# Middle modulation groups: PE transposes plus a ScalarE accumulated sum replace the selector matmul, with a quarter-bias table built on GpSimd

A Trainium2 kernel in raw Bass, reviewed for correctness before it was run.

## The reference

~~~python
import math
import jax, jax.numpy as jnp
from jax import lax
import numpy as np
D_MODEL = 1024
BATCH = 1
SEQ = 128
DEPTH = 1
DEC_BATCH = 1
DEC_SEQ = 512
PAST_LEN = 128
GRID_W = 64
N_HEADS = 8
N_KV_HEADS = 2
GROUP = N_HEADS // N_KV_HEADS
HEAD_DIM = 64
ATTN_WIDTH = N_HEADS * HEAD_DIM
KV_WIDTH = N_KV_HEADS * HEAD_DIM
WINDOW = 128
BLOCK = 128
ROPE_THETA = 10000.0
AXIS_DIM = HEAD_DIM // 2
AXIS_FREQS = AXIS_DIM // 2
CONV_CH = D_MODEL - ATTN_WIDTH
CONV_K = 31
CONV_PAD = CONV_K // 2
IN_WIDTH = ATTN_WIDTH + 2 * KV_WIDTH + 2 * CONV_CH
MIX_WIDTH = ATTN_WIDTH + CONV_CH
N_KEYS = 128
N_EXPERTS = N_KEYS * N_KEYS
PEER_HEADS = 8
PEER_QDIM = 256
PEER_HALF = PEER_QDIM // 2
PEER_TOPK = 16
PEER_TOKEN_BLOCK = 128
EPS = 1e-6
kernel_name = "hybrid_dit_swa_conformer_peer_step"
def rms_norm(x, g):
    xf = x.astype(jnp.float32)
    y = xf * lax.rsqrt(jnp.mean(xf * xf, axis=-1, keepdims=True) + EPS)
    return (y * g.astype(jnp.float32)).astype(x.dtype)
def layer_norm(x, g, b):
    xf = x.astype(jnp.float32)
    mu = jnp.mean(xf, axis=-1, keepdims=True)
    var = jnp.mean(jnp.square(xf - mu), axis=-1, keepdims=True)
    y = (xf - mu) * lax.rsqrt(var + EPS)
    return (y * g.astype(jnp.float32) + b.astype(jnp.float32)).astype(x.dtype)
def axial_rope_tables(seq_len):
    rows = seq_len // GRID_W
    row = jnp.repeat(jnp.arange(rows, dtype=jnp.float32), GRID_W)
    col = jnp.tile(jnp.arange(GRID_W, dtype=jnp.float32), rows)
    inv = ROPE_THETA ** (-jnp.arange(AXIS_FREQS, dtype=jnp.float32) / AXIS_FREQS)
    ang = jnp.concatenate([row[:, None] * inv, col[:, None] * inv], axis=-1)
    return jnp.cos(ang), jnp.sin(ang)
def apply_axial_rope(x, cos, sin):
    xf = x.astype(jnp.float32)
    c = cos[None, :, None, :]
    s = sin[None, :, None, :]
    def rot(t, cc, ss):
        t1, t2 = t[..., :AXIS_FREQS], t[..., AXIS_FREQS:]
        return jnp.concatenate([t1 * cc - t2 * ss, t2 * cc + t1 * ss], axis=-1)
    out = jnp.concatenate([
        rot(xf[..., :AXIS_DIM], c[..., :AXIS_FREQS], s[..., :AXIS_FREQS]),
        rot(xf[..., AXIS_DIM:], c[..., AXIS_FREQS:], s[..., AXIS_FREQS:])], axis=-1)
    return out.astype(x.dtype)
def modulation(cond, w_ada, b_ada):
    m = jax.nn.silu(cond) @ w_ada + b_ada
    return jnp.split(m, 6, axis=-1)
def project(h, w_in, q_norm, k_norm):
    B, S, _ = h.shape
    z = h @ w_in
    q = z[..., :ATTN_WIDTH].reshape(B, S, N_HEADS, HEAD_DIM)
    k = z[..., ATTN_WIDTH:ATTN_WIDTH + KV_WIDTH].reshape(B, S, N_KV_HEADS, HEAD_DIM)
    v = z[..., ATTN_WIDTH + KV_WIDTH:ATTN_WIDTH + 2 * KV_WIDTH].reshape(B, S, N_KV_HEADS, HEAD_DIM)
    u = z[..., ATTN_WIDTH + 2 * KV_WIDTH:]
    return rms_norm(q, q_norm), rms_norm(k, k_norm), v, u
def context_attention(q, k, v, sink):
    B, C = q.shape[:2]
    scale = 1.0 / math.sqrt(HEAD_DIM)
    qg = q.reshape(B, C, N_KV_HEADS, GROUP, HEAD_DIM)
    s = jnp.einsum('bqkgd,bckd->bkgqc', qg, k).astype(jnp.float32) * scale
    s_sink = jnp.broadcast_to(sink.astype(jnp.float32).reshape(1, N_KV_HEADS, GROUP, 1, 1), (B, N_KV_HEADS, GROUP, C, 1))
    p = jax.nn.softmax(jnp.concatenate([s_sink, s], axis=-1), axis=-1)[..., 1:].astype(v.dtype)
    o = jnp.einsum('bkgqc,bckd->bqkgd', p, v)
    return o.reshape(B, C, ATTN_WIDTH)
def latent_attention(q, k, v, k_ctx, v_ctx, sink):
    B, S = q.shape[:2]
    nb = S // BLOCK
    scale = 1.0 / math.sqrt(HEAD_DIM)
    qb = q.reshape(B, nb, BLOCK, N_KV_HEADS, GROUP, HEAD_DIM)
    pad = ((0, 0), (BLOCK, BLOCK), (0, 0), (0, 0))
    kp = jnp.pad(k, pad).reshape(B, nb + 2, BLOCK, N_KV_HEADS, HEAD_DIM)
    vp = jnp.pad(v, pad).reshape(B, nb + 2, BLOCK, N_KV_HEADS, HEAD_DIM)
    kw = jnp.concatenate([kp[:, :-2], kp[:, 1:-1], kp[:, 2:]], axis=2)
    vw = jnp.concatenate([vp[:, :-2], vp[:, 1:-1], vp[:, 2:]], axis=2)
    s_win = jnp.einsum('bnqkgd,bnjkd->bnkgqj', qb, kw).astype(jnp.float32) * scale
    a = jnp.arange(BLOCK)
    j = jnp.arange(3 * BLOCK)
    rel = j[None, :] - BLOCK - a[:, None]
    kpos = (jnp.arange(nb)[:, None] - 1) * BLOCK + j[None, :]
    valid = (jnp.abs(rel) <= WINDOW)[None] & ((kpos >= 0) & (kpos < S))[:, None, :]
    s_win = jnp.where(valid[None, :, None, None], s_win, -jnp.inf)
    s_ctx = jnp.einsum('bnqkgd,bckd->bnkgqc', qb, k_ctx).astype(jnp.float32) * scale
    s_sink = jnp.broadcast_to(sink.astype(jnp.float32).reshape(1, 1, N_KV_HEADS, GROUP, 1, 1),
                              (B, nb, N_KV_HEADS, GROUP, BLOCK, 1))
    p = jax.nn.softmax(jnp.concatenate([s_sink, s_win, s_ctx], axis=-1), axis=-1)
    p_win = p[..., 1:1 + 3 * BLOCK].astype(v.dtype)
    p_ctx = p[..., 1 + 3 * BLOCK:].astype(v.dtype)
    o = (jnp.einsum('bnkgqj,bnjkd->bnqkgd', p_win, vw)
         + jnp.einsum('bnkgqc,bckd->bnqkgd', p_ctx, v_ctx))
    return o.reshape(B, S, ATTN_WIDTH)
def conformer_conv(u, w_dw, b_dw, ln_g, ln_b, w_pw):
    x = u[..., :CONV_CH] * jax.nn.sigmoid(u[..., CONV_CH:])
    y = lax.conv_general_dilated(x, w_dw[:, None, :].astype(x.dtype), window_strides=(1,),
                                 padding=((CONV_PAD, CONV_PAD),),
                                 dimension_numbers=('NWC', 'WIO', 'NWC'),
                                 feature_group_count=CONV_CH) + b_dw
    y = jax.nn.silu(layer_norm(y, ln_g, ln_b))
    return y @ w_pw
def peer(h, w_q, sub_keys, u_tab, v_tab):
    B, S, D = h.shape
    T = B * S
    hf = h.reshape(T, D)
    q = (hf @ w_q).reshape(T, PEER_HEADS, 2, PEER_HALF)
    s1 = jnp.einsum('thd,hkd->thk', q[:, :, 0], sub_keys[:, 0])
    s2 = jnp.einsum('thd,hkd->thk', q[:, :, 1], sub_keys[:, 1])
    v1, i1 = lax.top_k(s1, PEER_TOPK)
    v2, i2 = lax.top_k(s2, PEER_TOPK)
    cand = (v1[..., :, None] + v2[..., None, :]).reshape(T, PEER_HEADS, PEER_TOPK * PEER_TOPK)
    sc, ci = lax.top_k(cand, PEER_TOPK)
    e = (jnp.take_along_axis(i1, ci // PEER_TOPK, axis=-1) * N_KEYS
         + jnp.take_along_axis(i2, ci % PEER_TOPK, axis=-1))
    g = jax.nn.softmax(sc.astype(jnp.float32), axis=-1).astype(h.dtype)
    nblk = T // PEER_TOKEN_BLOCK
    eb = e.reshape(nblk, PEER_TOKEN_BLOCK, PEER_HEADS * PEER_TOPK)
    gb = g.reshape(nblk, PEER_TOKEN_BLOCK, PEER_HEADS * PEER_TOPK)
    xb = hf.reshape(nblk, PEER_TOKEN_BLOCK, D)
    def block(args):
        xt, et, gt = args
        act = jnp.einsum('td,tkd->tk', xt, u_tab[et])
        return jnp.einsum('tk,tkd->td', jax.nn.gelu(act, approximate=False) * gt, v_tab[et])
    out = lax.map(block, (xb, eb, gb))
    return out.reshape(B, S, D)
def trunk_layer(x, cond, norm1, norm2, w_ada, b_ada, w_in, w_out, q_norm, k_norm, attn_sink,
                conv_dw, conv_dw_b, conv_ln_g, conv_ln_b, conv_pw, peer_wq, peer_keys, peer_u, peer_v,
                ctx_kv=None):
    sh1, sc1, g1, sh2, sc2, g2 = modulation(cond, w_ada, b_ada)
    h = rms_norm(x, norm1) * (1.0 + sc1) + sh1
    q, k, v, u = project(h, w_in, q_norm, k_norm)
    if ctx_kv is None:
        attn = context_attention(q, k, v, attn_sink)
        kv_out = (k, v)
    else:
        cos, sin = axial_rope_tables(x.shape[1])
        q = apply_axial_rope(q, cos, sin)
        k = apply_axial_rope(k, cos, sin)
        attn = latent_attention(q, k, v, ctx_kv[0], ctx_kv[1], attn_sink)
        kv_out = None
    conv = conformer_conv(u, conv_dw, conv_dw_b, conv_ln_g, conv_ln_b, conv_pw)
    x = x + g1 * (jnp.concatenate([attn, conv], axis=-1) @ w_out)
    h2 = rms_norm(x, norm2) * (1.0 + sc2) + sh2
    x = x + g2 * peer(h2, peer_wq, peer_keys, peer_u, peer_v)
    return x, kv_out
def setup_inputs(seed: int = 0) -> dict:
    key = jax.random.key(seed)
    ks = jax.random.split(key, 24)
    f = jnp.float32
    n = lambda k, shape, s: jax.random.normal(k, shape, f) * s
    return {
        "x_prompt": n(ks[0], (BATCH, SEQ, D_MODEL), 1.0),
        "x_sample": n(ks[1], (DEC_BATCH, DEC_SEQ, D_MODEL), 1.0),
        "cache_k": n(ks[2], (DEC_BATCH, DEPTH, PAST_LEN, N_KV_HEADS, HEAD_DIM), 1.0),
        "cache_v": n(ks[3], (DEC_BATCH, DEPTH, PAST_LEN, N_KV_HEADS, HEAD_DIM), 1.0),
        "c": n(ks[4], (DEC_BATCH, D_MODEL), 1.0),
        "c_ctx": n(ks[5], (D_MODEL,), 1.0),
        "norm1": 1.0 + n(ks[6], (DEPTH, D_MODEL), 0.01),
        "norm2": 1.0 + n(ks[7], (DEPTH, D_MODEL), 0.01),
        "w_ada": n(ks[8], (DEPTH, D_MODEL, 6 * D_MODEL), 0.5 * D_MODEL ** -0.5),
        "b_ada": n(ks[9], (DEPTH, 6 * D_MODEL), 0.02),
        "w_in": n(ks[10], (DEPTH, D_MODEL, IN_WIDTH), D_MODEL ** -0.5),
        "w_out": n(ks[11], (DEPTH, MIX_WIDTH, D_MODEL), MIX_WIDTH ** -0.5),
        "q_norm": 1.0 + n(ks[12], (DEPTH, HEAD_DIM), 0.01),
        "k_norm": 1.0 + n(ks[13], (DEPTH, HEAD_DIM), 0.01),
        "attn_sink": n(ks[14], (DEPTH, N_HEADS), 0.5),
        "conv_dw": n(ks[15], (DEPTH, CONV_K, CONV_CH), CONV_K ** -0.5),
        "conv_dw_b": n(ks[16], (DEPTH, CONV_CH), 0.02),
        "conv_ln_g": 1.0 + n(ks[17], (DEPTH, CONV_CH), 0.01),
        "conv_ln_b": n(ks[18], (DEPTH, CONV_CH), 0.02),
        "conv_pw": n(ks[19], (DEPTH, CONV_CH, CONV_CH), CONV_CH ** -0.5),
        "peer_wq": n(ks[20], (DEPTH, D_MODEL, PEER_HEADS * PEER_QDIM), D_MODEL ** -0.5),
        "peer_keys": n(ks[21], (DEPTH, PEER_HEADS, 2, N_KEYS, PEER_HALF), PEER_HALF ** -0.5),
        "peer_u": n(ks[22], (DEPTH, N_EXPERTS, D_MODEL), D_MODEL ** -0.5),
        "peer_v": n(ks[23], (DEPTH, N_EXPERTS, D_MODEL), 1.0),
    }
def reference(x_prompt, x_sample, cache_k, cache_v, c, c_ctx, norm1, norm2, w_ada, b_ada, w_in, w_out,
              q_norm, k_norm, attn_sink, conv_dw, conv_dw_b, conv_ln_g, conv_ln_b, conv_pw,
              peer_wq, peer_keys, peer_u, peer_v):
    cond_ctx = c_ctx.reshape(1, 1, D_MODEL)
    cond_lat = c[:, None, :]
    xp = x_prompt
    xs = x_sample
    new_ks = []
    new_vs = []
    for l in range(DEPTH):
        w = (norm1[l], norm2[l], w_ada[l], b_ada[l], w_in[l], w_out[l], q_norm[l], k_norm[l], attn_sink[l],
             conv_dw[l], conv_dw_b[l], conv_ln_g[l], conv_ln_b[l], conv_pw[l],
             peer_wq[l], peer_keys[l], peer_u[l], peer_v[l])
        xp, (k_c, v_c) = trunk_layer(xp, cond_ctx, *w)
        new_ks.append(k_c)
        new_vs.append(v_c)
        xs, _ = trunk_layer(xs, cond_lat, *w, ctx_kv=(cache_k[:, l], cache_v[:, l]))
    new_k = jnp.stack(new_ks, axis=1)
    new_v = jnp.stack(new_vs, axis=1)
    return (xp, xs, new_k, new_v)
_drawn_inputs = setup_inputs
def setup_inputs(seed=0):
    import zlib
    import numpy as np
    out = dict(_drawn_inputs(seed))
    spreads = {}
    factors = {'cache_k': 3.197,
     'cache_v': 11.356,
     'norm1': 5.718,
     'norm2': 11.131,
     'q_norm': 8.0,
     'k_norm': 5.518,
     'attn_sink': 8.0,
     'conv_dw_b': 4.348,
     'conv_ln_g': 36.58,
     'conv_ln_b': 17.754}
    for name, (base, spread) in spreads.items():
        noise = np.random.default_rng([zlib.crc32(name.encode()), seed]).standard_normal(out[name].shape)
        drawn = base * np.exp(spread * noise) if base else spread * noise
        out[name] = __import__('jax').numpy.asarray(drawn.astype(out[name].dtype))
    for name, factor in factors.items():
        out[name] = (out[name] * factor).astype(out[name].dtype)
    return out
~~~

## The kernel before

This version passed the check below.

Parts that the change does not touch are left out, as marked.

~~~python
from contextlib import ExitStack
import concourse.bass as bass
from concourse import mybir
F32 = mybir.dt.float32
F32R = mybir.dt.float32r
BF16 = mybir.dt.bfloat16
U32 = mybir.dt.uint32
ACT = mybir.ActivationFunctionType
ALU = mybir.AluOpType
AX_X = mybir.AxisListType.X
P = 128
D = 1024
DC = D // P
T_L, T_P = 512, 128
N = T_L + T_P
TILES = N // P
TP = TILES - 1
ORDER = (4, 3, 2, 1, 0)
N_GATHER = 2
N_DENSE = TILES - N_GATHER
ND = N_DENSE * P
HEADS, KV, HD = 8, 2, 64
QC = HEADS * HD // P
QK = QC + 1
CC = 4
TAPS, PAD = 31, 15
NY = T_L + PAD + T_P
YP = T_L + PAD
PH = 8
SB = 2 * PH
TOP = 16
SLOTS = PH * TOP
KEYS = 128
EPS = 1e-6
SCALE = HD ** -0.5
MASKED = -1e30
RUNS = [(0, 1, 16), (1, 1, 8), (2, 1, 5), (3, 1, 4), (4, 1, 3), (5, 3, 2), (8, 8, 1)]
CAND = sum(n * w for _, n, w in RUNS)
EARLY = TOP // 2
EARLY_RUNS = [(0, 1, 0, 8), (1, 1, 0, 4), (2, 2, 0, 2), (4, 4, 0, 1)]
LATE_RUNS = [(0, 1, 8, 16), (1, 1, 4, 8), (2, 1, 2, 5), (3, 1, 2, 4), (4, 1, 1, 3), (5, 3, 1, 2), (8, 8, 0, 1)]
ID_RUNS = EARLY_RUNS + LATE_RUNS
N_EARLY = sum(n * (w1 - w0) for _, n, w0, w1 in EARLY_RUNS)
# ... lines 44 to 49 left out
RING = 4
N_ADA1, N_IN, N_ADA2, N_PW, N_OUT, N_WQ, N_ADA3 = 16, 14, 24, 4, 8, 16, 8
S_PW, S_OUT, S_WQ, S_ADA3, S_END = 54, 58, 66, 82, 90
ADA_G = 4
N_MID = N_ADA2 // ADA_G
ADA_H = ADA_G // 2
N_HALF = N_ADA2 // ADA_H
GROUPS1 = N_ADA1 // ADA_G
ADA_SEQ = (0, 4, 8, 14)
IN_SEQ = (12, 13)
TURN_BANK = (7, 6, 7, 4)
N_LEAD = 18
IN_KINDS = [("a", 0), ("g", 0), ("a", 1), ("g", 1), ("k", 0), ("a", 2), ("g", 2), ("q", 1), ("q", 2), ("a", 3), ("g", 3), ("q", 3), ("q", 4), ("v", 0)]
PARTNER_RUNS = P // (HD // 4)
QK_BLOCK = [b for b, (kind, _) in enumerate(IN_KINDS) if kind in "kq"]
SUM_AFTER = {0: 5, 1: 8, 2: 9}
SPREAD_IN = {6: 0, 9: 1, 10: 2}
PARTNERS_BEHIND = {6: 0, 9: 1, 10: 2, 12: 3, 13: 4}
MID_HALVES = {b: (b - 1,) for b in range(1, N_HALF + 1)}
MID_COPY = {b: b // 2 - 1 for b in range(2, N_HALF + 1, 2)}
MID_TURN = {b: b // 2 - 1 for b in range(3, N_HALF + 2, 2)}
def in_block(b):
    return IN_SEQ[b] if b < 2 else N_LEAD + b - 2 + ADA_H * sum(len(MID_HALVES.get(a, ())) for a in range(b))
def in_done(b):
    return N_LEAD - 1 + b if b < 2 else in_block(b) + 1
def mid_bank(b):
    return 7 if b == N_IN - 1 else 6
def half_block(b, j):
    return (in_block(b) + 1 if b > 1 else N_LEAD) + ADA_H * j
V_NORM1, V_NORM2, V_BADA, V_COND, V_QG, V_KG, V_CW, V_CB, V_LG, V_LB, V_SINK = 0, 8, 16, 64, 80, 81, 82, 206, 210, 214, 218
V_END = V_SINK + HEADS
C_ID, C_SEL, C_MASK, C_IOTA, C_SUM, C_COS, C_SIN, C_AT = 0, 128, 130, 770, 898, 900, 1412, 1924
C_END = C_AT + CAND
COLS = 32
M_SH1, M_SC1, M_G1, M_SH2, M_SC2, M_G2 = (8 * i for i in range(6))
GSTEPS = SLOTS // 16
NUMBER_STEPS = 2 + len(ID_RUNS)
HEAD_STEPS = 2 * 5 * TILES + len(RUNS) + 5 * TILES + 2
TOP_STEPS = 2 * 5 * TILES + len(RUNS) + 4 * TILES
N_SUMMED = TILES - N_GATHER
GR = 4
GB = 16
JB = 8
STEPS = KEYS // JB
TG = 32
NG = ND // TG
QUAD = 4
GELU_AT = 84
FETCH_AT = (2, 3, 4, 5)
SLOT_BANK = (4, 5, 7)
# ... lines 100 to 112 left out
UNITS = attention_units()
N_UNITS = len(UNITS)
SQ_UNIT = 6
TAP_OPS = TAPS + 1
def build(nc, x_in, wblk, vecs, consts, kctx, vctx, keys, table, ublk, vtab, y_out, o_k, o_v):
    ctx = ExitStack()
    with ctx:
        def sb(name, shape, dt=F32):
            return ctx.enter_context(nc.sbuf_tensor(name, shape, dt))
        def sem(name):
            return ctx.enter_context(nc.semaphore(name))
        x = sb("x", [P, DC, N])
        vec = sb("vec", [P, V_END])
        con = sb("con", [P, C_END])
        ones = sb("ones", [P, P])
        mod = sb("mod", [P, 48, 2])
        gain = sb("gain", [P, 2, 2, DC])
        qshift = sb("qshift", [P, 2, 2])
        scond = sb("scond", [P, DC, COLS])
        idxu = sb("idxu", [P, TILES, SLOTS], U32)
        gw = sb("gw", [P, TILES, SLOTS])
        ef = sb("ef", [P, TILES, SLOTS])
        h2tok = sb("h2tok", [P, N_GATHER, D])
        bestf = sb("bestf", [P, TILES, 2, TOP])
        top = sb("top", [P, TILES, TOP])
        topi = sb("topi", [P, TILES, TOP], U32)
        topf = sb("topf", [P, TILES, TOP], BF16)
        den = sb("den", [P, TILES * PH])
        rr = sb("rr", [P, QK, KV * TILES])
        mx, nm, sd, rs, es, rd = (sb(n, [P, 3, 4]) for n in ("mx", "nm", "sd", "rs", "es", "rd"))
        warm = sb("warm", [P, 1])
        ixr = sb("ixr", [P, 2, 8], U32)
        av, ge, cf = (sb(n, [P, GB]) for n in ("av", "ge", "cf"))
        eT = sb("eT", [P, ND], U32)
        e1T, e2T, gT = (sb(n, [P, ND]) for n in ("e1T", "e2T", "gT"))
        slab = sb("slab", [P, 38400])
        def view(c0, *shape):
            n = 1
            for k in shape:
                n *= k
            flat = slab[:, c0:c0 + n]
            names = "abcd"[:len(shape)]
            if len(shape) == 1:
                return flat
            return flat.rearrange(f"p ({' '.join(names)}) -> p {' '.join(names)}", **dict(zip(names, shape)))
        h = view(0, DC, N)
        ring = view(5120, RING, DC, P)
        keyT = view(9216, SB, P)
        lead = [view(5120 + 1024 * j, DC, P) for j in range(12)] + [view(28016 + 1024 * j, DC, P) for j in range(2)] + [view(c0, DC, P) for c0 in (17408, 18432, 21872, 22896)]
        z = view(11264, QK, N)
        GLW = PAD + T_L + PAD + T_P + PAD
# ... lines 164 to 201 left out
        rows = view(11264, GR, 2 * D)
        gin = view(33792, 2, NG, QUAD * TG)
        wgt = view(36864, 4, ND)
        scaled_out = view(33792, 4 * N_DENSE, P)
        slab_at = nc.lookup_mloc(slab).addr
        def split(name, c0, shape):
            return nc.alloc_sbuf_tensor_at(name, shape, F32R, offset=slab_at + 4 * c0)
        whi, uhi, vhi = split("whi", 0, [P, 2, ND]), split("uhi", 768, [P, 2, DC, P]), split("vhi", 3072, [P, 2, D])
        ulo, vlo, wlo = split("ulo", 5120, [P, 4, DC, P]), split("vlo", 19456, [P, 4, D]), split("wlo", 36864, [P, 4, ND])
        mhi, mlo = split("mhi", 19824, [P, DC, N]), split("mlo", 11904, [P, DC, N])
        ohi, olo = split("ohi", 24944, [P, 2, DC, P]), split("olo", 36352, [P, 2, DC, P])
        vlo0 = split("vlo0", 35584, [P, D])
        hhi, hlo = split("hhi", 27648, [P, DC, ND]), split("hlo", 30720, [P, DC, ND])
        g_dram = nc.dram_tensor("g_dram", [KEYS // QUAD, P, NG, QUAD * TG], F32).ap()
        psum = ctx.enter_context(nc.psum_tensor("psum", [P, 8, 512], F32))
        def bank(b, n=1):
            return psum[:, b:b + n, :].rearrange("p a n -> p (a n)")
        ld_vec = sem("ld_vec"); ld_x = sem("ld_x"); ld_con = sem("ld_con"); ld_sel = sem("ld_sel"); ld_key = sem("ld_key"); cond_zero = sem("cond_zero"); ones_set = sem("ones_set"); cond_set = sem("cond_set")
        mod_set = sem("mod_set"); row_copied = sem("row_copied"); ada_tp = sem("ada_tp"); blk_done = sem("blk_done")
        squares = sem("squares"); sums = sem("sums"); sums_read = sem("sums_read"); inverse = sem("inverse"); root = sem("root"); piled = sem("piled"); x_squared = sem("x_squared")
        scaled = sem("scaled"); h_ready = sem("h_ready"); lin_act = sem("lin_act"); lin_dve = sem("lin_dve"); spread = sem("spread")
        znorm = sem("znorm"); rd_set = sem("rd_set"); rd_turned = sem("rd_turned"); rd_laid = sem("rd_laid"); root_summed = sem("root_summed"); root_inverse = sem("root_inverse"); rooted = sem("rooted"); partners_in = [sem("partners_in0"), sem("partners_in1")]; turned_by_sin = sem("turned_by_sin"); qk_ready = sem("qk_ready"); sc_done = sem("sc_done")
        sc_read = sem("sc_read"); mx_ready = sem("mx_ready"); ex_done = sem("ex_done"); p_ready = sem("p_ready"); tp_done = sem("tp_done")
        tp_read = sem("tp_read"); pv_done = sem("pv_done"); attn_ready = sem("attn_ready"); conv_step = sem("conv_step")
        centred = sem("centred"); yscaled = sem("yscaled"); y_ready = sem("y_ready"); sk_done = sem("sk_done"); sk_read = sem("sk_read")
        slot_summed = sem("slot_summed"); less_set = sem("less_set"); exped = sem("exped"); picked = sem("picked"); found = sem("found"); looked = sem("looked")
        ranked = sem("ranked"); folded = sem("folded"); number_step = sem("number_step"); valued = sem("valued"); valued_early = sem("valued_early"); folded_early = sem("folded_early"); h2_tp = sem("h2_tp"); xg_ready = sem("xg_ready"); shift_laid = sem("shift_laid"); q_scaled = sem("q_scaled"); q_shift = sem("q_shift"); mix_hi = sem("mix_hi"); mix_lo = sem("mix_lo"); out_hi = sem("out_hi"); out_lo = sem("out_lo")
        h2_tok = sem("h2_tok"); dve_step = sem("dve_step"); topk_step = sem("topk_step"); paced = sem("paced")
        paced_pool = sem("paced_pool"); by_slot = sem("by_slot"); slot_number = sem("slot_number"); slot_set = sem("slot_set"); tried = sem("tried"); dense_looked = sem("dense_looked"); halves_set = sem("halves_set"); row_numbers_set = sem("row_numbers_set")
        hot_a_set = sem("hot_a_set"); hot_b_set = sem("hot_b_set"); hot_c_set = sem("hot_c_set"); away_set = sem("away_set")
        g_made = sem("g_made"); v_first = sem("v_first"); w_first = sem("w_first"); whi_first = sem("whi_first"); wlo_first = sem("wlo_first"); quad_in = [sem("quad_in0"), sem("quad_in1")]; g_laid = sem("g_laid"); hsplit = sem("hsplit"); uhi_set = sem("uhi_set"); ulo_set = sem("ulo_set")
        vhi_set = sem("vhi_set"); vlo_set = sem("vlo_set"); act_done = sem("act_done"); gel_set = sem("gel_set"); w_set = sem("w_set")
        whi_set = sem("whi_set"); wlo_set = sem("wlo_set"); out_done = sem("out_done"); row_used = sem("row_used")
        ix_copied = sem("ix_copied"); dots = sem("dots"); gelued = sem("gelued"); coef = sem("coef");
        summed = sem("summed"); evacuated = sem("evacuated"); fin_tp = sem("fin_tp"); fin_read = sem("fin_read"); fin_scaled = sem("fin_scaled"); fin_added = sem("fin_added"); stored = sem("stored")
        kv_stored = sem("kv_stored")
        lead_in = [sem(f"lead_in{i}") for i in range(N_LEAD)]
        ring_in = [sem(f"ring_in{i}") for i in range(RING)]
        u_in, v_in, g_in, g_out = ([sem(f"{n}{i}") for i in range(2)] for n in ("u_in", "v_in", "g_in", "g_out"))
        row_in = [sem(f"row_in{i}") for i in range(GR)]
        block = ctx.enter_context(nc.Block())
        def V(col, n=1):
            return vec[:, col:col + n]
        ident = con[:, C_ID:C_ID + P]
# ... lines 246 to 265 left out
        def _(sp):
            def load(blk, n):
                def one(j, i=None):
                    at = blk + j
                    src = wblk[at] if i is None else wblk[bass.ds(i * RING + at, 1)].rearrange("a p c n -> (a p) c n")
                    sp.wait_ge(blk_done, at - RING + 1 if i is None else i * RING + (at - RING + 1))
                    sp.dma_start(ring[:, at % RING], src).then_inc(ring_in[at % RING], 16)
                whole = n // RING
# ... lines 274 to 276 left out
                for j in range(whole * RING, n):
                    one(j)
            sp.dma_start(vec[:], vecs).then_inc(ld_vec, 16)
            sp.dma_start(lead[0], wblk[0]).then_inc(lead_in[0], 16)
            sp.dma_start(x[:], x_in).then_inc(ld_x, 16)
            sp.dma_start(con[:, 0:C_MASK], consts[:, 0:C_MASK]).then_inc(ld_sel, 16)
            for j in range(1, N_LEAD):
                sp.dma_start(lead[j], wblk[j]).then_inc(lead_in[j], 16)
            sp.wait_ge(blk_done, ADA_G)
            for at in range(N_LEAD, N_LEAD + RING):
                sp.dma_start(ring[:, at % RING], wblk[at]).then_inc(ring_in[at % RING], 16)
# ... lines 288 to 320 left out
            quads = KEYS // QUAD
            sp.wait_ge(blk_done, S_END)
            for b in range(2):
                u_pair(b, slice(b, b + 1))
# ... lines 325 to 364 left out
        def _(pe):
            def weights(seq, i=None):
                if seq < N_LEAD:
                    pe.wait_ge(lead_in[seq], 16)
                    return lead[seq]
                n = 16 * ((seq - N_LEAD) // RING + 1)
                pe.wait_ge(ring_in[seq % RING], n if i is None else i * 16 + n)
                return ring[:, seq % RING]
            def ada(seq, b, j0=0, j1=ADA_G):
                for j in range(j0, j1):
                    w = weights(seq + j - j0)
                    for c in range(DC):
                        at = COLS * (c % 4)
                        last = pe.matmul(psum[at:at + COLS, b, j * P:(j + 1) * P], scond[:, c, :], w[:, c, :], start=(c < 4), stop=(c >= DC - 4))
                    last.then_inc(blk_done, 1)
            def ada_turn(rows_, b, g):
                for j in range(ADA_G):
                    col = 2 * (ADA_G * g + j)
                    last = pe.matmul(psum[:, b, col:col + 2], rows_[:, j * P:(j + 1) * P], con[:, C_SEL:C_SEL + 2], start=True, stop=True)
                return last
            def both(dst, w, src, l0, p0, start, stop):
                pe.matmul(dst[:, 0:512], w, src[:, l0:l0 + T_L], start=start, stop=stop)
                return pe.matmul(dst[:, 512:N], w, src[:, p0:p0 + T_P], start=start, stop=stop)
            def column_sum(src, chunks, k):
                if k:
                    pe.wait_ge(sums_read, k)
                for c in range(chunks):
                    last = both(stat, ones[:], src[:, c, :], 0, T_L, c == 0, c == chunks - 1)
                last.then_inc(sums, 1)
            def linear(dst, w, src, chunks=DC, p0=T_L, fresh=None, gated=False):
                for c in range(chunks):
                    if fresh is not None:
                        pe.wait_ge(h_ready, fresh + c + 1)
                    if gated:
                        pe.wait_ge(y_ready, c + 1)
                    last = both(dst, w[:, c, :], src[:, c, :], 0, p0, c == 0, c == chunks - 1)
                last.then_inc(blk_done, 1)
            pe.wait_ge(ones_set, 1)
            pe.wait_ge(cond_set, 1)
            pe.wait_ge(ld_sel, 16)
            def first_turn(g):
                pe.wait_ge(row_copied, g + 1)
                ada_turn(modrow[0][:, g], TURN_BANK[g], g).then_inc(ada_tp, 1)
            def first_chunk(c):
                pe.wait_ge(h_ready, c + 1)
                for b in range(2):
                    w = weights(IN_SEQ[b])
                    last = both(lin[b], w[:, c, :], h[:, c, :], 0, T_L, c == 0, c == DC - 1)
                    if c == DC - 1:
                        last.then_inc(blk_done, 1)
            ada(ADA_SEQ[0], 0)
            pe.wait_ge(squares, 1)
# ... lines 417 to 426 left out
            first_chunk(0)
            pe.wait_ge(mod_set, 1)
            first_turn(2)
            for c in range(1, 3):
                first_chunk(c)
            pe.wait_ge(mod_set, 2)
            ada(ADA_SEQ[3], 6)
            first_chunk(3)
# ... lines 435 to 448 left out
            def spread_root(c):
# ... lines 450 to 454 left out
                last.then_inc(spread, 1)
            pe.wait_ge(mod_set, GROUPS1)
            ada(half_block(1, 0), 7, 0, ADA_H)
            for b, (kind, _) in enumerate(IN_KINDS):
# ... lines 459 to 462 left out
                if kind == "v":
                    for t in range(TILES):
# ... lines 465 to 467 left out
                        if t == TILES - 1:
                            last.then_inc(blk_done, 1)
                        if t == 0:
                            root_sums(QK - 1)
                        if t == TILES - 2:
                            spread_root(QK - 1)
                else:
                    for c in range(DC):
                        last = both(lin[b % 2], w[:, c, :], h[:, c, :], 0, T_L, c == 0, c == DC - 1)
                        if c == DC - 1:
                            last.then_inc(blk_done, 1)
                        if c == 5 and b in SPREAD_IN:
                            spread_root(SPREAD_IN[b])
                        if c == 2 and b == QK_BLOCK[QK - 1]:
                            root_sums(QK - 2)
                        if c == 6 and b == QK_BLOCK[QK - 1]:
                            spread_root(QK - 2)
                if b in MID_TURN:
                    pe.wait_ge(row_copied, GROUPS1 + MID_TURN[b] + 1)
                    pe.wait_ge(mod_set, GROUPS1 + MID_TURN[b])
                    ada_turn(modrow[1][:, MID_TURN[b] % 2], mid_bank(b), 0).then_inc(ada_tp, 1)
                for j, i in enumerate(MID_HALVES.get(b, ())):
                    ada(half_block(b, j), 7, ADA_H * (i % 2), ADA_H * (i % 2 + 1))
                for c, at in SUM_AFTER.items():
                    if b == at:
                        root_sums(c)
            def score(un):
                t, pair, spans, _, _ = UNITS[un]
                if un == SQ_UNIT + 3:
                    pe.wait_ge(sums_read, 3)
                for cc in range(2):
                    k = 2 * un + cc
                    if k >= 2:
                        pe.wait_ge(sc_read, 2 * k - 2)
                    for at, own, t0, m in spans:
                        for g in range(KV):
                            part = slice(HD * g, HD * g + HD)
                            kt = z[part, 0, t0 * P:(t0 + m) * P] if own else kc[part, :]
                            last = pe.matmul(psum[:, 4 + 2 * cc + g, at * P:(at + m) * P], z[part, 1 + 2 * pair + cc, t * P:(t + 1) * P], kt,
# ... lines 507 to 542 left out
            pe.wait_ge(znorm, QK)
            pe.wait_ge(mod_set, GROUPS1 + N_MID)
            score(0)
            score(1)
# ... lines 547 to 571 left out
            def out_block(j):
# ... lines 573 to 576 left out
                for c in range(DC):
                    if not j and c == DC - 1:
                        pe.wait_ge(mix_lo, DC)
                    for k, (w, m) in enumerate(((ohi[:, j % 2], mhi), (ohi[:, j % 2], mlo), (olo[:, j % 2], mhi))):
                        for part in range(2):
                            last = pe.matmul(lin[j % 2][:, 512 * part:512 * part + half_cols], w[:, c, :], m[:, c, half_cols * part:half_cols * (part + 1)],
                                             start=(c == 0 and k == 0), stop=(c == DC - 1 and k == 2))
                last.then_inc(blk_done, 1)
            pe.wait_ge(mod_set, GROUPS1 + N_MID)
            for j in range(N_OUT):
                out_block(j)
            def early_queries(j):
                pe.wait_ge(lin_dve, N_OUT + j)
                w = weights(S_WQ + j)
                for c in range(DC):
# ... lines 592 to 595 left out
                    if j == 0 and c == 3:
# ... lines 597 to 599 left out
                        both(stat, ones[:], h[:, DC - 1, :], 0, T_L, False, True).then_inc(sums, 1)
                last.then_inc(blk_done, 1)
            pe.wait_ge(shift_laid, 1)
            for j in range(2):
# ... lines 604 to 638 left out
            tile_turn(1)
            pe.wait_ge(row_copied, GROUPS1 + (N_ADA2 + N_ADA3) // ADA_G)
            pe.wait_ge(sk_read, SB)
            for g in range(N_ADA3 // ADA_G):
                last = ada_turn(modrow[2][:, g], 6, g)
            last.then_inc(ada_tp, 1)
            for k in range(N_DENSE):
                pe.wait_ge(picked, 1)
                pe.wait_ge(dense_looked, 2 * (k + 1))
                pe.wait_ge(slot_summed, 1 + N_SUMMED * (PH - 1))
                pe.transpose(psum[:, SLOT_BANK[k], 0:P], ef[:, N_GATHER + k, :], ident)
                pe.transpose(psum[:, SLOT_BANK[k], P:2 * P], gw[:, N_GATHER + k, :], ident).then_inc(by_slot, 1)
            pe.wait_ge(mod_set, GROUPS1 + 1 + N_MID)
            pe.wait_ge(h2_tok, 2 * N_GATHER)
            early = [(n, c, k) for n in range(2) for c in range(DC) for k in range(3)]
# ... lines 654 to 747 left out
        def _(act):
            def add_shift(half, col, chunks=range(DC)):
                for c in chunks:
                    act.wait_ge(scaled, DC * half + c + 1)
                    act.activation(h[:, c, 0:T_L], h[:, c, 0:T_L], ACT.Identity, bias=mod[:, col + c, 0:1])
                    act.activation(h[:, c, T_L:N], h[:, c, T_L:N], ACT.Identity, bias=mod[:, col + c, 1:2]).then_inc(h_ready, 1)
            act.wait_ge(ld_vec, 16)
            act.wait_ge(cond_zero, 1)
            act.activation(scond[:, :, 0:2], V(V_COND, 2 * DC).rearrange("p (c k) -> p c k", k=2), ACT.Silu).then_inc(cond_set, 1)
# ... lines 757 to 761 left out
            def copy_rows(done, dst, b):
                act.wait_ge(blk_done, done)
                act.copy(dst, psum[:, b, :]).then_inc(row_copied, 1)
            copy_rows(ADA_G, modrow[0][:, 0], 0)
            copy_rows(2 * ADA_G, modrow[0][:, 1], 1)
# ... lines 767 to 779 left out
                    act.dma_start(rope[run * r:run * (r + 1), c % 2, 1, :], z[run * (r ^ 1):run * (r ^ 1) + run, c, 0:T_L]).then_inc(partners_in[c % 2], 16)
            for b, (kind, c) in enumerate(IN_KINDS):
                act.wait_ge(blk_done, in_done(b))
                src = lin[b % 2][:, 0:N]
                if kind == "v":
                    act.copy(vtok.rearrange("p t n -> p (t n)"), src).then_inc(lin_act, 1)
                elif kind in "kq":
                    act.copy(z[:, c, :], src)
                    if c >= 2:
                        act.wait_ge(root_summed, c - 1)
                    act.activation(zsq[:, c % 2, :], src, ACT.Square).then_inc(lin_act, 1)
                else:
                    left, right, func = (ga, gap, ACT.Copy) if kind == "a" else (gg, ggp, ACT.Sigmoid)
                    act.activation(left[:, c, :], src[:, 0:T_L], func)
                    act.activation(right[:, c, :], src[:, T_L:N], func).then_inc(lin_act, 1)
                if b in MID_TURN:
                    g = MID_TURN[b]
                    act.wait_ge(ada_tp, GROUPS1 + g + 1)
                    for j in range(ADA_G):
                        col = M_G1 + ADA_G * g + j
                        last = act.activation(mod[:, col, :], psum[:, mid_bank(b), 2 * j:2 * j + 2], ACT.Identity, bias=V(V_BADA + col))
                    last.then_inc(mod_set, 1)
                if b in MID_COPY:
                    g = MID_COPY[b]
                    copy_rows(half_block(b, len(MID_HALVES[b]) - 1) + ADA_H, modrow[1][:, g % 2], 7)
                for c, at in enumerate((5, 8, 9, 11, 12)):
                    if b == at:
                        act.wait_ge(root_inverse, c + 1)
                        if c >= 2:
                            act.wait_ge(spread, c - 1)
                        act.activation(roots[:, c % 2, :].rearrange("p (t d) -> p t d", d=HD), rr[:, c, :].unsqueeze(2).broadcast_to([P, KV * TILES, HD]), ACT.Sqrt)\
                            .then_inc(rooted, 1)
                if b in PARTNERS_BEHIND:
                    fetch_partners(PARTNERS_BEHIND[b])
            def exps(un):
                b, nk = un % 3, UNITS[un][4]
                act.wait_ge(mx_ready, un + 1)
                for j in range(4):
                    act.activation(sm[b][:, j, 0:nk * P], sm[b][:, j, 0:nk * P], ACT.Exp, bias=nm[:, b, j:j + 1], accum_out=rs[:, b, j:j + 1])
                act.activation(es[:, b, :], sd[:, b, :], ACT.Exp).then_inc(ex_done, 1)
            def lay(un):
# ... lines 821 to 839 left out
            def gate(c):
                act.wait_ge(yscaled, c + 1)
                act.activation(y[:, c, :], y[:, c, :], ACT.Silu, bias=V(V_LB + c), scale=V(V_LG + c)).then_inc(y_ready, 1)
            for c in range(CC):
                gate(c)
# ... lines 845 to 849 left out
            def out_lead(j):
                seq = S_OUT + j
                act.wait_ge(ring_in[seq % RING], 16 * ((seq - N_LEAD) // RING + 1))
                if j >= 2:
                    act.wait_ge(blk_done, seq - 1)
                act.copy(ohi[:, j % 2], ring[:, seq % RING]).then_inc(out_hi, 1)
            for b in range(N_PW):
                act.wait_ge(blk_done, S_PW + b + 1)
                act.copy(mhi[:, QC + b], lin[b % 2][:, 0:N]).then_inc(mix_hi, 1)
                act.sem_inc(lin_act, 1)
# ... lines 860 to 870 left out
            def finish_query(j):
                act.wait_ge(blk_done, S_WQ + j + 1)
                act.copy(qshift[:, j, :], lin[j][:, N:N + 2]).then_inc(q_shift, 1)
                act.wait_ge(q_shift, j + 1)
                act.wait_ge(q_scaled, j + 1)
                act.activation(q[:, j, 0:T_L], q[:, j, 0:T_L], ACT.Identity, bias=qshift[:, j, 0:1])
                act.activation(q[:, j, T_L:N], q[:, j, T_L:N], ACT.Identity, bias=qshift[:, j, 1:2]).then_inc(lin_act, 1)
            act.wait_ge(kv_stored, 32)
            finish_query(0)
# ... lines 880 to 883 left out
            def query(b):
                act.wait_ge(blk_done, S_WQ + b + 1)
                if b >= RING:
                    act.wait_ge(sk_done, b + 1 - RING)
# ... lines 888 to 943 left out
            def distance(b):
                if b % (P // 4) == 0:
                    act.wait_ge(halves_set, b * 4 // P + 1)
                col = token_of(b) + 3
                act.activation(away[:, b % 4, :], con[:, C_IOTA:C_IOTA + KEYS], ACT.Abs, bias=e2T[:, col:col + 1], scale=-1.0).then_inc(away_set, 1)
            def hot_row(b):
                col = token_of(b) + 3
# ... lines 951 to 1050 left out
        def _(v):
# ... lines 1052 to 1055 left out
            def settle():
                v.wait_ge(dve_step, steps[0])
            def read_mod(k, b, n, col):
                v.wait_ge(ada_tp, GROUPS1 - 1 + k)
                bias = V(V_BADA + col, n).unsqueeze(2).broadcast_to([P, n, 2])
                v.tensor_tensor(mod[:, col:col + n, :], psum[:, b, 0:2 * n].rearrange("p (c k) -> p c k", k=2), bias, ALU.add).then_inc(mod_set, 1)
                v.wait_ge(mod_set, GROUPS1 - 1 + k)
            def norm_gain(half, scale_col, norm_col):
                for k in range(2):
# ... lines 1065 to 1072 left out
            def read_pair(g):
                v.wait_ge(ada_tp, g + 1)
                pair = slice(2 * g, 2 * g + 2)
                bias = V(V_BADA, 2 * DC).rearrange("p (s c) -> p s c", s=2)[:, :, pair].unsqueeze(3).broadcast_to([P, 2, 2, 2])
                v.tensor_tensor(mod[:, 0:2 * DC, :].rearrange("p (s c) k -> p s c k", s=2)[:, :, pair, :],
                                psum[:, TURN_BANK[g], 2 * ADA_G * g:2 * ADA_G * (g + 1)].rearrange("p (s c k) -> p s c k", s=2, c=2), bias, ALU.add).then_inc(mod_set, 1)
                v.wait_ge(mod_set, g + 1)
                step(v.scalar_tensor_tensor(out=gain[:, 0, :, pair], in0=mod[:, M_SC1 + 2 * g:M_SC1 + 2 * g + 2, :].rearrange("p c k -> p k c"), scalar=1.0,
                                            in1=V(V_NORM1 + 2 * g, 2).unsqueeze(1).broadcast_to([P, 2, 2]), op0=ALU.add, op1=ALU.mult))
# ... lines 1082 to 1110 left out
            v.sem_inc(lin_dve, 1)
            v.wait_ge(ld_vec, 16)
            v.wait_ge(ld_x, 16)
            for k in range(2):
# ... lines 1115 to 1178 left out
            def mask_and_max(un):
# ... lines 1180 to 1185 left out
                for j in range(4):
                    v.wait_ge(sc_done, 2 * un + j // 2 + 1)
                    v.tensor_tensor_reduce(out=sm[b][:, j, 0:w], in0=psum[:, 4 + j, 0:w], in1=con[:, C_MASK + m0 * P:C_MASK + m0 * P + w], scale=SCALE,
                                           scalar=sink[:, j:j + 1], op0=ALU.add, op1=ALU.max, accum_out=mx[:, b, j:j + 1]).then_inc(sc_read, 1)
                v.wait_ge(sc_read, 4 * un + 4)
                step(v.tensor_scalar(nm[:, b, :], mx[:, b, :], -1.0, None, ALU.mult))
# ... lines 1192 to 1245 left out
            mixed(N_UNITS - 1)
            v.wait_ge(mod_set, GROUPS1 + N_MID)
            norm_gain(1, M_SC2, V_NORM2)
            def out_rest(j):
# ... lines 1250 to 1257 left out
            for j in range(N_OUT):
                v.wait_ge(blk_done, S_OUT + j + 1)
                for c0, c1, at, k in ((0, N // 2, 0, 0), (N // 2, T_L, 512, 0), (T_L, N, 512 + T_L - N // 2, 1)):
                    last = v.scalar_tensor_tensor(out=x[:, j, c0:c1], in0=lin[j % 2][:, at:at + c1 - c0], scalar=mod[:, M_G1 + j, k:k + 1], in1=x[:, j, c0:c1],
# ... lines 1262 to 1265 left out
                if j == 0:
                    v.tensor_copy(xg[:, :, N:N + 2], mod[:, M_SH2:M_SH2 + DC, :]).then_inc(shift_laid, 1)
                if j >= 2:
                    v.wait_ge(squares, 3 + j)
# ... lines 1270 to 1423 left out
            for k in range(N_DENSE):
                v.wait_ge(slot_set, k + 1)
                for b in range(k * P // 4, (k + 1) * P // 4):
# ... lines 1427 to 1434 left out
                    v.tensor_tensor(hot_a[:, b % 4, m0:4, :], con[:, C_IOTA:C_IOTA + KEYS].unsqueeze(1).broadcast_to(wide),
                                    e1T[:, col:col + 4 - m0].unsqueeze(2).broadcast_to(wide), ALU.is_equal).then_inc(hot_b_set, 1)
                    within = b % (P // 4)
                    if k + 1 < N_DENSE:
# ... lines 1439 to 1462 left out
            def dot(n, jj, k, e):
                sl = 2 * jj + e
                v.wait_ge(row_in[sl % GR], 8 * n - 8 * (jj % (GR // 2)) + 16)
                v.scalar_tensor_tensor(out=rows[:, sl % GR, 0:D], in0=rows[:, sl % GR, 0:D], scalar=1.0, in1=h2tok[:, k, :],
                                       op0=ALU.mult, op1=ALU.mult, accum_out=av[:, sl:sl + 1]).then_inc(dots, 1)
            def add_row(n, jj, k, e, fresh=False):
                sl = 2 * jj + e
# ... lines 1470 to 1533 left out
            for k in range(N_GATHER):
                v.tensor_tensor(accs[k][:, 0, :], accs[k][:, 0, :], accs[k][:, 1, :], ALU.add).then_inc(summed, 1)
            def take(k, half, turned):
                v.wait_ge(fin_tp, turned)
                for j in range(4):
                    xc, scale = final_x(k, 4 * half + j)
                    v.scalar_tensor_tensor(out=xc, in0=psum[:, final_bank(k, half), j * P:(j + 1) * P], scalar=scale, in1=xc, op0=ALU.mult, op1=ALU.add).then_inc(fin_read, 1)
            take(0, 0, 1)
            take(0, 1, 2)
            take(1, 0, 4)
            take(1, 1, 5)
            take(2, 0, 6)
            take(3, 0, 8)
            take(4, 0, 10)
        @block.gpsimd
        def _(pool):
            pool.memset(scond[:], 0.0).then_inc(cond_zero, 1)
            pool.memset(ones[:], 1.0).then_inc(ones_set, 1)
            def look_up(i, order, hit_early, hit_late, half_early, half_late):
                pool.wait_ge(ranked, i + 1)
                pool.sem_inc(paced_pool, 1)
                pool.tensor_copy(bestf[:], besti).then_inc(number_step, 1)
                pool.wait_ge(number_step, i * NUMBER_STEPS + 1)
                pool.sem_inc(paced_pool, 1)
                pool.tensor_scalar(bestf[:, :, 0, :], bestf[:, :, 0, :], float(KEYS), None, ALU.mult).then_inc(number_step, 1)
                pool.wait_ge(number_step, i * NUMBER_STEPS + 2)
                at = 0
                for i0, rows_, w0, w1 in ID_RUNS:
                    w = w1 - w0
                    shape = [P, TILES, rows_, w]
                    pool.tensor_tensor(eid[:, :, at:at + rows_ * w].rearrange("p h (r w) -> p h r w", r=rows_),
                                       bestf[:, :, 0, i0:i0 + rows_].unsqueeze(3).broadcast_to(shape),
                                       bestf[:, :, 1, w0:w1].unsqueeze(2).broadcast_to(shape), ALU.add).then_inc(number_step, 1)
                    at += rows_ * w
                pool.wait_ge(number_step, (i + 1) * NUMBER_STEPS)
                pool.wait_ge(found, 2 * i + 2)
                if len(order) > N_GATHER:
# ... lines 1571 to 1597 left out
            def fetch_pair(n, jj, copies, static=False):
# ... lines 1599 to 1603 left out
                for e in range(2):
                    sl = 2 * q_ + e
                    pool.wait_ge(row_used, 2 * n + (e + 1 - GR))
                    fetch_row(sl, half, sl % 8)
            pool.wait_ge(row_copied, (N_ADA1 + N_ADA2 + N_ADA3) // ADA_G)
            pool.wait_ge(ada_tp, GROUPS1 + 1 + N_MID)
            pool.wait_ge(hsplit, 2)
            pool.wait_ge(h2_tok, 2 * N_GATHER)
# ... lines 1612 to 1667 left out
def kernel(x_prompt, x_sample, cache_k, cache_v, c, c_ctx, norm1, norm2, w_ada, b_ada, w_in, w_out, q_norm, k_norm, attn_sink,
# ... lines 1669 to 1697 left out
    vecs = np.zeros((P, V_END), np.float32)
    def put(col, x):
        x = np.asarray(x)
        vecs[:, col:col + x.shape[1]] = x
# ... lines 1702 to 1705 left out
    put(V_QG, np.tile(np.asarray(q_norm[0]), 2)[:, None])
    put(V_KG, np.tile(np.asarray(k_norm[0]), 2)[:, None])
# ... lines 1708 to 1727 left out
    args = [nc.dram_tensor(n, x.shape, F32, kind="ExternalInput").ap() for n, x in ins.items()]
    args += [nc.dram_tensor(n, x, F32, kind="ExternalOutput").ap() for n, x in outs.items()]
# ... lines 1730 to 1737 left out
~~~

## The change

The six middle groups of modulation columns were turned from rows to columns by fp32 matmuls against a two-column selector. The change uses PE transposes instead, so each group fills one PSUM bank with four 128-column blocks. ScalarE then picks the four partial sums of a condition with a stride of 32, adds a quarter of the bias to each, and lets `accum_out` write the total into `mod`. GpSimd prepares the quarter bias once at the start.

~~~diff
--- before.py
+++ after.py
@@ -140,8 +140,10 @@
         den = sb("den", [P, TILES * PH])
         rr = sb("rr", [P, QK, KV * TILES])
         mx, nm, sd, rs, es, rd = (sb(n, [P, 3, 4]) for n in ("mx", "nm", "sd", "rs", "es", "rd"))
         warm = sb("warm", [P, 1])
+        quarter_bias = sb("quarter_bias", [P, 48])
+        spill = sb("spill", [P, ADA_G])
         ixr = sb("ixr", [P, 2, 8], U32)
         av, ge, cf = (sb(n, [P, GB]) for n in ("av", "ge", "cf"))
         eT = sb("eT", [P, ND], U32)
         e1T, e2T, gT = (sb(n, [P, ND]) for n in ("e1T", "e2T", "gT"))
@@ -216,9 +218,9 @@
         psum = ctx.enter_context(nc.psum_tensor("psum", [P, 8, 512], F32))
         def bank(b, n=1):
             return psum[:, b:b + n, :].rearrange("p a n -> p (a n)")
         ld_vec = sem("ld_vec"); ld_x = sem("ld_x"); ld_con = sem("ld_con"); ld_sel = sem("ld_sel"); ld_key = sem("ld_key"); cond_zero = sem("cond_zero"); ones_set = sem("ones_set"); cond_set = sem("cond_set")
-        mod_set = sem("mod_set"); row_copied = sem("row_copied"); ada_tp = sem("ada_tp"); blk_done = sem("blk_done")
+        mod_set = sem("mod_set"); quarter_set = sem("quarter_set"); row_copied = sem("row_copied"); ada_tp = sem("ada_tp"); blk_done = sem("blk_done")
         squares = sem("squares"); sums = sem("sums"); sums_read = sem("sums_read"); inverse = sem("inverse"); root = sem("root"); piled = sem("piled"); x_squared = sem("x_squared")
         scaled = sem("scaled"); h_ready = sem("h_ready"); lin_act = sem("lin_act"); lin_dve = sem("lin_dve"); spread = sem("spread")
         znorm = sem("znorm"); rd_set = sem("rd_set"); rd_turned = sem("rd_turned"); rd_laid = sem("rd_laid"); root_summed = sem("root_summed"); root_inverse = sem("root_inverse"); rooted = sem("rooted"); partners_in = [sem("partners_in0"), sem("partners_in1")]; turned_by_sin = sem("turned_by_sin"); qk_ready = sem("qk_ready"); sc_done = sem("sc_done")
         sc_read = sem("sc_read"); mx_ready = sem("mx_ready"); ex_done = sem("ex_done"); p_ready = sem("p_ready"); tp_done = sem("tp_done")
@@ -381,8 +383,12 @@
                 for j in range(ADA_G):
                     col = 2 * (ADA_G * g + j)
                     last = pe.matmul(psum[:, b, col:col + 2], rows_[:, j * P:(j + 1) * P], con[:, C_SEL:C_SEL + 2], start=True, stop=True)
                 return last
+            def mid_turn(rows_, b):
+                for j in range(ADA_G):
+                    last = pe.transpose(psum[:, b, j * P:(j + 1) * P], rows_[:, j * P:(j + 1) * P], ident)
+                return last
             def both(dst, w, src, l0, p0, start, stop):
                 pe.matmul(dst[:, 0:512], w, src[:, l0:l0 + T_L], start=start, stop=stop)
                 return pe.matmul(dst[:, 512:N], w, src[:, p0:p0 + T_P], start=start, stop=stop)
             def column_sum(src, chunks, k):
@@ -484,9 +490,9 @@
                             spread_root(QK - 2)
                 if b in MID_TURN:
                     pe.wait_ge(row_copied, GROUPS1 + MID_TURN[b] + 1)
                     pe.wait_ge(mod_set, GROUPS1 + MID_TURN[b])
-                    ada_turn(modrow[1][:, MID_TURN[b] % 2], mid_bank(b), 0).then_inc(ada_tp, 1)
+                    mid_turn(modrow[1][:, MID_TURN[b] % 2], mid_bank(b)).then_inc(ada_tp, 1)
                 for j, i in enumerate(MID_HALVES.get(b, ())):
                     ada(half_block(b, j), 7, ADA_H * (i % 2), ADA_H * (i % 2 + 1))
                 for c, at in SUM_AFTER.items():
                     if b == at:
@@ -794,11 +800,14 @@
                     act.activation(right[:, c, :], src[:, T_L:N], func).then_inc(lin_act, 1)
                 if b in MID_TURN:
                     g = MID_TURN[b]
                     act.wait_ge(ada_tp, GROUPS1 + g + 1)
+                    act.wait_ge(quarter_set, 1)
                     for j in range(ADA_G):
                         col = M_G1 + ADA_G * g + j
-                        last = act.activation(mod[:, col, :], psum[:, mid_bank(b), 2 * j:2 * j + 2], ACT.Identity, bias=V(V_BADA + col))
+                        parts = psum[:, mid_bank(b), j * P:(j + 1) * P].rearrange("p (g r) -> p r g", r=COLS)
+                        for k in range(2):
+                            last = act.activation(spill[:], parts[:, k, :], ACT.Identity, bias=quarter_bias[:, col:col + 1], accum_out=mod[:, col, k:k + 1])
                     last.then_inc(mod_set, 1)
                 if b in MID_COPY:
                     g = MID_COPY[b]
                     copy_rows(half_block(b, len(MID_HALVES[b]) - 1) + ADA_H, modrow[1][:, g % 2], 7)
@@ -1548,8 +1557,10 @@
         @block.gpsimd
         def _(pool):
             pool.memset(scond[:], 0.0).then_inc(cond_zero, 1)
             pool.memset(ones[:], 1.0).then_inc(ones_set, 1)
+            pool.wait_ge(ld_vec, 16)
+            pool.tensor_scalar(quarter_bias[:], V(V_BADA, 48), 0.25, None, ALU.mult).then_inc(quarter_set, 1)
             def look_up(i, order, hit_early, hit_late, half_early, half_late):
                 pool.wait_ge(ranked, i + 1)
                 pool.sem_inc(paced_pool, 1)
                 pool.tensor_copy(bestf[:], besti).then_inc(number_step, 1)
~~~

## The check

The check is the build for the chip, then a run in the instruction-level simulator with its race detector on. The run must end, and the outputs must be finite and agree with the reference within bounds. The ways it can end:

A. it passes
B. a data race: two accesses to the same memory (SBUF, PSUM or DRAM) that nothing orders, a PSUM bank conflict among them
C. a semaphore race: a wait that different increments can meet, or an increment or clear that is not ordered with a wait and can change what the wait sees
D. deadlock or hang: instructions wait on each other for ever, whether the build finds the cycle, the simulator stops, or the run times out
E. NaN or inf turns up in an output or on the way
F. wrong values: finite, but they differ from the reference by more than the check allows
G. a read of memory that was never written or still holds another tile's data, or an access out of bounds
H. the build refuses the kernel: no space, an operand or instruction that the hardware rules do not allow, or a check of the builder such as low-precision accumulation
I. the chip stops the program with an error

## The review, before the run

**Index arithmetic.** `ada` writes its partial sums at partitions `COLS * (c % 4)`, so condition k of quarter g sits on row 32g + k. After `pe.transpose` of `rows_[:, j*P:(j+1)*P]` that row is PSUM column j·128 + 32g + k. The view `"p (g r) -> p r g"` with r=32, then `parts[:, k, :]`, gives columns k, 32+k, 64+k and 96+k. Input and `spill` are both [P, 4]. The sum is Σx + 4·0.25·b = Σx + b, and 0.25·b is exact. Columns run over 16 + 4g + j = 16..39, inside the 48 of `quarter_bias`.

**Uninitialised reads.** All 128 rows of `modrow[1]` hold data. The four `at` offsets cover every quadrant, and `scond` columns 2..31 are zeroed by the memset, so the identity product meets no NaN. Both k columns of `mod[:, col, :]` are written. `ident` lies in `con[:, 0:C_MASK]`, covered by `pe.wait_ge(ld_sel, 16)`.

**`accum_out`.** `exps` already writes `rs` this way over three rotating buffers, with no clearing in the code shown. It therefore appears to overwrite rather than add.

**PSUM footprint.** The turn grows from columns 0:8 to the full 512 of bank 6 (bank 7 at b=13).
- Bank 6 between turns: `pe.wait_ge(mod_set, GROUPS1 + MID_TURN[b])` holds each turn until ScalarE has read the previous one. For g=0 this is `mod_set` ≥ 4, after the first groups were read.
- Bank 7 at b=13: the last half is written at b=12. `row_copied` ≥ 4+5+1 = 10 shows that ScalarE copied it out before the turn.
- After the loop, `score(0)` waits for `mod_set` 10, after the last ScalarE read.
- The bodies of `root_sums` and `spread_root` are not shown. If root sums share bank 6, each one is consumed before the next turn, because `spread_root(c)` should follow `rooted`, hence `root_inverse`. Unordered sharing by different engines would already have been a bank conflict before the change.
- Written-bits: four transposes packed in one bank accumulate nothing. The Trainium skill's PSUM page calls this packing safe. The old `start=True` turns cleared the same bank anyway.

**Semaphores.** `ada_tp` and `mod_set` still get one increment per group, so all later thresholds hold. `quarter_set` has one increment, and all six ScalarE waits are for 1. GpSimd waits only for `ld_vec` 16, raised by one DMA, so no cycle arises. `mod_set` rides on the eighth activation, and the queue is in order.

**Same-engine hazards.** `spill` is overwritten by eight activations per group with no wait between them. This is write after write in one in-order queue, and nobody reads `spill`. Existing waits such as `act.wait_ge(q_shift, j + 1)` guard a read after a write, which does not occur here. PE accumulation already relies on unsignalled same-engine rewrites. This is a remaining doubt if the detector is stricter on ScalarE.

**Reuse of `modrow[1]`.** Group g+2 overwrites the slot of group g. The copy comes after ScalarE has waited for g's `ada_tp`, so the transposes have finished reading.

**Space.** The visible tensors add up to about 209.3 KB per partition, and the change adds 208 bytes. The Trainium skill's SBUF page gives about 208 KiB usable, so this fits. `split` looks up `slab_at`, so the aliases move with the slab. About 154 semaphores are named, below the 256 on the core, of which some are reserved.

**Legality.** GpSimd touches SBUF only. Transpose input and output look fp32 alike. The ScalarE read of PSUM with step 32 is legal.

**Numerics.** Only how the four fp32 partial sums and the bias are added changes. PEER's top-k can turn a last-bit change into a different expert, but only at a near tie.

Least trusted: the full-bank write into bank 6 beside the hidden `root_sums` and `spread_root`, then the repeated `spill` writes.

A 80%, B 9%, C 1%, D 1%, E 1%, F 4%, G 1%, H 3%, I 0%.

Forecast: A

## The result

The version failed with a data race.

~~~text
RaceCondition: Single-core race (core 0)
WRITE(spill) without proper synchronization with prior op WRITE(spill) which is Activation instruction #37, but this WRITE is only synchronized with Activation instructions through #34.
Prior Instruction I-4120 : ACT Activation wait:S[quarter_set]>=1 out=[dt.float32@spill_set:[[4, 128], [1, 4]], dt.float32@mod_set+32:[[96, 128], [1, 1]]] in=[dt.float32@psum_set+3072:[[4096, 128], [32, 4]], dt.float32@quarter_bias_set+16:[[48, 128], [1, 1]], 1, 0] func=ActivationFunctionType.Identity 
Current Instruction I-4121 : ACT Activation out=[dt.float32@spill_set:[[4, 128], [1, 4]], dt.float32@mod_set+33:[[96, 128], [1, 1]]] in=[dt.float32@psum_set+3073:[[4096, 128], [32, 4]], dt.float32@quarter_bias_set+16:[[48, 128], [1, 1]], 1, 0] func=ActivationFunctionType.Identity 
~~~

## The repair

A later version passed the same check. Against the failing version:

~~~diff
--- before.py
+++ after.py
@@ -136,19 +136,18 @@
         bestf = sb("bestf", [P, TILES, 2, TOP])
         top = sb("top", [P, TILES, TOP])
         topi = sb("topi", [P, TILES, TOP], U32)
         topf = sb("topf", [P, TILES, TOP], BF16)
         den = sb("den", [P, TILES * PH])
         rr = sb("rr", [P, QK, KV * TILES])
         mx, nm, sd, rs, es, rd = (sb(n, [P, 3, 4]) for n in ("mx", "nm", "sd", "rs", "es", "rd"))
         warm = sb("warm", [P, 1])
         quarter_bias = sb("quarter_bias", [P, 48])
-        spill = sb("spill", [P, ADA_G])
         ixr = sb("ixr", [P, 2, 8], U32)
         av, ge, cf = (sb(n, [P, GB]) for n in ("av", "ge", "cf"))
         eT = sb("eT", [P, ND], U32)
         e1T, e2T, gT = (sb(n, [P, ND]) for n in ("e1T", "e2T", "gT"))
         slab = sb("slab", [P, 38400])
         def view(c0, *shape):
             n = 1
             for k in shape:
                 n *= k
@@ -800,19 +799,19 @@
                     act.activation(right[:, c, :], src[:, T_L:N], func).then_inc(lin_act, 1)
                 if b in MID_TURN:
                     g = MID_TURN[b]
                     act.wait_ge(ada_tp, GROUPS1 + g + 1)
                     act.wait_ge(quarter_set, 1)
                     for j in range(ADA_G):
                         col = M_G1 + ADA_G * g + j
                         parts = psum[:, mid_bank(b), j * P:(j + 1) * P].rearrange("p (g r) -> p r g", r=COLS)
                         for k in range(2):
-                            last = act.activation(spill[:], parts[:, k, :], ACT.Identity, bias=quarter_bias[:, col:col + 1], accum_out=mod[:, col, k:k + 1])
+                            last = act.activation(parts[:, k, :], parts[:, k, :], ACT.Identity, bias=quarter_bias[:, col:col + 1], accum_out=mod[:, col, k:k + 1])
                     last.then_inc(mod_set, 1)
                 if b in MID_COPY:
                     g = MID_COPY[b]
                     copy_rows(half_block(b, len(MID_HALVES[b]) - 1) + ADA_H, modrow[1][:, g % 2], 7)
                 for c, at in enumerate((5, 8, 9, 11, 12)):
                     if b == at:
                         act.wait_ge(root_inverse, c + 1)
                         if c >= 2:
                             act.wait_ge(spread, c - 1)
~~~

## Which parts matter

Each of these was run through the same check:

- only the part of the repair at lines 809 to 809 (from `last = act.activation(spill[:], parts[:, k, :], ACT.Identity, bias=qua`) of the failing version: passed the check

## Why

**The fault.** In every middle group, all eight ScalarE activations send their unwanted elementwise output to one buffer, with no wait between them:

`last = act.activation(spill[:], parts[:, k, :], ACT.Identity, bias=quarter_bias[:, col:col + 1], accum_out=mod[:, col, k:k + 1])`

Only `accum_out` matters to the kernel; `spill` takes the elementwise result because the instruction needs an output. Its shape is `[P, ADA_G]`, so each activation writes the same four words on 128 partitions. The only increment, `last.then_inc(mod_set, 1)`, follows the loops, so no wait can hold one of the eight until an earlier one has finished.

**How the message comes about.** The addresses identify the pair.
- `mod` is [P, 48, 2], so `mod_set+32` is column 16, k = 0, and `mod_set+33` is column 16, k = 1. With `M_G1` = 16 this is g = 0, j = 0.
- PSUM offset 3072 is 6·512, the start of bank 6, which is `mid_bank(3)`. Offset 3073 is the k = 1 view. `MID_TURN` maps b = 3 to g = 0.

These are the first two activations of the first group. The first carries the wait for `quarter_set`; the second carries none. Both outputs are `spill_set:[[4, 128], [1, 4]]`. The detector knows ScalarE work to be complete only through #34, from earlier waits, and the first activation is #37. Issue order between ScalarE activations is not completion to the detector, so it reports the second write. The `accum_out` targets do not collide: they are different words.

**Extent.** A group has seven consecutive pairs of this kind, 42 over the six groups. From one group to the next the writes are ordered. The PE waits for `mod_set` at `GROUPS1 + MID_TURN[b]` before its transposes, and ScalarE then waits for their `ada_tp`. The run stops at the first pair, so the other 41 follow from the code, not from the tool.

**The repair.** The output becomes `parts[:, k, :]`, the same four PSUM words the activation reads. For block j and condition k these are columns 128j + k, +32, +64 and +96 of the bank. The eight sets in a group are disjoint, so no address is written twice without order. No line shown needs the turned values later. The next turn of the bank waits for `mod_set`, and after the loop the PE waits for `GROUPS1 + N_MID` before `score(0)`.

This removes the unordered pair rather than hiding it. The new write stays in a bank ScalarE was already reading, so the waits that guarded the read also guard the write. The output is fp32, which the PSUM write rule in the Trainium skill's "PSUM — Partial Sum Buffer" allows.

The run with only the activation line changed passed, with `spill` still declared. Deleting the declaration is therefore tidying. The transposes, the quarter bias and the `quarter_set` wait are unchanged in the passing version, so they were not at fault.

An eight-slot scratch, one slot per (j, k), should also clear the report, since groups are ordered already. That was not run.

**Not settled.** The message does not say which instruction is #34 or which wait established it.

## On a chip

Nothing shown points to harm on a chip: no line reads `spill`, every activation writes the sum that matters to its own word of `mod`, and `last.then_inc(mod_set, 1)` sits on the final activation of the group. The Trainium skill's "PSUM — Partial Sum Buffer" calls the ScalarE queue strict FIFO, so even the order of the discarded writes is probably kept, but no measurement shown covers two overlapping ScalarE writes. On this evidence only the checker objects.

## The review in hindsight

The review reached the exact place and talked itself out of it: "This is write after write in one in-order queue, and nobody reads `spill`." It leaned on queue order counting as ordering for the detector, and on the buffer having no reader, and kept the opposite only as "a remaining doubt if the detector is stricter on ScalarE". The check's own terms are two accesses that nothing orders, and two writes satisfy them.

The precedent it called on was weak: "PE accumulation already relies on unsignalled same-engine rewrites" concerns accumulating matmuls on another engine and says nothing of ScalarE activations.

The printed kernel held a closer guide. `exps` writes a separate `sm[b][:, j, ...]` for each j. `dot` on VectorE, which also wants only its `accum_out`, puts its product back into its own input, `out=rows[:, sl % GR, 0:D]`. Neither sends successive results of its loop to one shared scratch without a wait. The review had itself counted eight writes with no wait between them; the step it missed was to treat them as unordered.

The review listed these writes second among the places to distrust and gave B 9%, while putting the full-bank write to bank 6 first. That write was not reported in any run.

## What to carry to other kernels

When an instruction is used only for its accumulator, check where its elementwise output goes: a dummy buffer shared by successive instructions with no wait between them can be a write-write race for the detector, even on one engine and with no reader. Consider giving each instruction its own slot, or its own input as output where nothing later needs that input, and check that the memory accepts the write and that the next user of it already waits. A precedent for unsignalled rewrites should come from the same kind of instruction on the same engine.
